# A change to a kernel

A Trainium2 kernel in raw Bass. Each change is traced through the code before it is run; then its result is given, and at the end why.

## The inputs

From the reference program:

~~~python
D_MODEL = 1024
BATCH = 1
SEQ = 512
DEPTH = 2
DEC_BATCH = 8
DEC_SEQ = 16
PAST_LEN = 512
CHUNK = 64
D_MIX = D_MODEL
H_A = 8
HEAD_DIM = 64
N_KV = 2
GROUP = H_A // N_KV
H_IDX = 8
D_IDX = 64
TOPK_MAX = 256
Q_BLOCK = 128
NUM_BUCKETS = 32
MAX_DISTANCE = 128
H_B = 4
DK_B = 64
DV_B = 64
C_CONV = 256
CONV_W = 31
D_FF = 2816
EPS = 1e-6
WIDTH_A = H_A * HEAD_DIM
WIDTH_B = H_B * DV_B
WIDTH_C = C_CONV
SPLIT_SIZES = (H_A * HEAD_DIM, N_KV * HEAD_DIM, N_KV * HEAD_DIM, H_IDX * D_IDX, D_IDX, H_IDX,
               H_B * DK_B, H_B * DK_B, H_B * DV_B, H_B * DV_B, 2 * C_CONV)
D_IN = sum(SPLIT_SIZES)
SPLIT_POINTS = tuple(int(v) for v in np.cumsum(SPLIT_SIZES)[:-1])
kernel_name = "hybrid_stream_dsa_hgrn2_conv_step"
_drawn_inputs = setup_inputs
def setup_inputs(seed: int = 0) -> dict:
    key = jax.random.key(seed)
    ks = jax.random.split(key, 32)
    f32 = jnp.float32
    nrm = lambda k, shape, scale: jax.random.normal(k, shape, f32) * scale
    gain = lambda k, shape: 1.0 + 0.05 * jax.random.normal(k, shape, f32)
    return {
        "x_prompt": nrm(ks[0], (BATCH, SEQ, D_MODEL), 1.0),
        "x_sample": nrm(ks[1], (DEC_BATCH, DEC_SEQ, D_MODEL), 1.0),
        "cache_attn_k": nrm(ks[2], (DEPTH, DEC_BATCH, PAST_LEN, N_KV, HEAD_DIM), 1.0),
        "cache_attn_v": nrm(ks[3], (DEPTH, DEC_BATCH, PAST_LEN, N_KV, HEAD_DIM), 1.0),
        "cache_idx_k": nrm(ks[4], (DEPTH, DEC_BATCH, PAST_LEN, D_IDX), 1.0),
        "state_hgrn": nrm(ks[5], (DEPTH, DEC_BATCH, H_B, DK_B, DV_B), 0.5),
        "state_conv": nrm(ks[6], (DEPTH, DEC_BATCH, CONV_W - 1, C_CONV), 0.5),
        "norm_ffn1": gain(ks[7], (DEPTH, 2, D_MODEL)),
        "ffn1_w_gate_up": nrm(ks[8], (DEPTH, D_MODEL, 2 * D_FF), D_MODEL ** -0.5),
        "ffn1_w_down": nrm(ks[9], (DEPTH, D_FF, D_MODEL), D_FF ** -0.5),
        "norm_mix": gain(ks[10], (DEPTH, 2, D_MODEL)),
        "w_in": nrm(ks[11], (DEPTH, D_MODEL, D_IN), D_MODEL ** -0.5),
        "w_out": nrm(ks[12], (DEPTH, D_MIX, D_MODEL), D_MIX ** -0.5),
        "rel_bias": nrm(ks[13], (NUM_BUCKETS, H_A), 0.5),
        "hgrn_lb_logits": nrm(ks[14], (DEPTH, H_B * DK_B), 1.0),
        "hgrn_gnorm": gain(ks[15], (DEPTH, DV_B)),
        "conv_w": nrm(ks[16], (DEPTH, CONV_W, C_CONV), CONV_W ** -0.5),
        "conv_b": nrm(ks[17], (DEPTH, C_CONV), 0.02),
        "conv_ln_g": gain(ks[18], (DEPTH, C_CONV)),
        "conv_ln_b": nrm(ks[19], (DEPTH, C_CONV), 0.02),
        "norm_ffn2": gain(ks[20], (DEPTH, 2, D_MODEL)),
        "ffn2_w_gate_up": nrm(ks[21], (DEPTH, D_MODEL, 2 * D_FF), D_MODEL ** -0.5),
        "ffn2_w_down": nrm(ks[22], (DEPTH, D_FF, D_MODEL), D_FF ** -0.5),
    }
def setup_inputs(seed=0):
    import zlib
    import numpy as np
    out = dict(_drawn_inputs(seed))
    spreads = {}
    factors = {'conv_ln_b': 2.763}
    for name, (base, spread) in spreads.items():
        noise = np.random.default_rng([zlib.crc32(name.encode()), seed]).standard_normal(out[name].shape)
        drawn = base * np.exp(spread * noise) if base else spread * noise
        out[name] = __import__('jax').numpy.asarray(drawn.astype(out[name].dtype))
    for name, factor in factors.items():
        out[name] = (out[name] * factor).astype(out[name].dtype)
    return out
~~~

## The kernel

This version passes the check below. Parts that the changes do not touch are left out, as marked.

~~~python
from contextlib import ExitStack
import concourse.bass as bass
from concourse import mybir
F32 = mybir.dt.float32
F32R = mybir.dt.float32r
I32 = mybir.dt.int32
ALU = mybir.AluOpType
ACT = mybir.ActivationFunctionType
DEPTH, D, DFF = 2, 1024, 2816
SEQ, NS, LS, PAST = 512, 8, 16, 512
TOK = SEQ + NS * LS
HALF = TOK // 2
KD = D // 128
KF = DFF // 128
KA_F, KB_F = 12, KF - 12
WSLOT = KD * 256
# ... lines 17 to 23 left out
LALL = PAST + LS
# ... lines 25 to 29 left out
NREL = 656
P_FFN1, P_PREV, P_MIX, P_MIXED, P_FFN2, P_FFN1D = 0, 8, 16, 24, 32, 40
P_TAP, P_CB, P_LNG, P_LNB, P_GN = 48, 48 + 2 * TAPS, 50 + 2 * TAPS, 52 + 2 * TAPS, 54 + 2 * TAPS
NPAR = P_GN + 1
C_ID, C_BLK, C_HEAD, C_BM = 0, 128, 256, 384
NCONST = 392
ARENA = 4 * WSLOT + 14 * TOK
def build(nc, ins, outs):
    stack = ExitStack()
    with stack:
# ... lines 40 to 42 left out
        def sem(name):
            s = stack.enter_context(nc.semaphore(name))
            all_sems.append(s)
            return s
# ... lines 47 to 57 left out
        hid = at("hid", [128, 2, KA_F, TOK], F32R, "proj")
# ... lines 59 to 66 left out
        ps = stack.enter_context(nc.psum_tensor("ps", [128, 8, 512], F32))
        mix = hf[:, 1]
        ident = cst[:, C_ID:C_ID + 128]
# ... lines 70 to 87 left out
        carve = Carve(4 * WSLOT)
# ... lines 89 to 102 left out
        stored = sem("stored")
        par_in = sem("par_in")
        y_zero = sem("y_zero")
        const_in, table_ready, table_out, ones_ready = (
            sem("const_in"), sem("table_ready"), sem("table_out"), sem("ones_ready"))
        lb_step, table_mm, x_in, lb_exp = sem("lb_step"), sem("table_mm"), sem("x_in"), sem("lb_exp")
# ... lines 109 to 115 left out
        with nc.Block() as block:
            @block.sync
            def _(sp):
                for dst, src in ((cst[:], ins["consts"]), (t_rel, ins["rel_bias"]),
                                 (t_hot, ins["bucket_hot"]), (t_lbe[:, 0:4], ins["lb"])):
                    sp.dma_start(dst, src).then_inc(const_in, 16)
                sp.dma_start(x[:], ins["x"]).then_inc(x_in, 16)
                sp.wait_ge(table_ready, 2)
                sp.dma_start(ins["table"], t_neg.unsqueeze(1).to_broadcast([8, 128, NREL])).then_inc(table_out, 16)
# ... lines 125 to 133 left out
            def _(act):
                for c in range(2):
                    act.wait_ge(table_mm, c + 1)
                    act.activation(t_neg[:, c * (NREL // 2):(c + 1) * (NREL // 2)], ps[0:8, c, 0:NREL // 2],
                                   ACT.Copy, scale=8.0).then_inc(table_ready, 1)
                act.wait_ge(lb_step, 3)
                act.activation(t_lbe[:, 0:4], t_lbe[:, 4:8], ACT.Exp).then_inc(lb_exp, 1)
# ... lines 141 to 186 left out
        w_in = [sem(f"w_in{j}") for j in range(2)]
        w_hi, w_lo = sem("w_hi"), sem("w_lo")
        used = sem("used")
        evac = sem("evac")
        FFN1, PROJ = 0, KF + 2 * KD
        OUTP = PROJ + 12
        FFN2 = OUTP + 4
        def load(sp, n, j, src, size=WSLOT):
            sp.dma_start(stage[:, j, 0:size], src).then_inc(w_in[j], 16)
        def load_pairs(sp, n0, count, src, size=WSLOT):
            with sp.Fori(0, count // 2) as i:
                for j in range(2):
                    sp.wait_ge(w_lo, i * 2 + (n0 + j - 1))
                    load(sp, n0, j, src(i, j), size)
# ... lines 201 to 203 left out
        def split_lo(dve, i, j, n0):
            dve.wait_ge(w_hi, i * 2 + (n0 + j + 1))
            dve.tensor_tensor(wr[:, j, 1], stage[:, j], wr[:, j, 0].bitcast(F32), ALU.subtract).then_inc(w_lo, 1)
# ... lines 207 to 210 left out
        def product_tile(pe, j, k, c, width, size, v, start, stop):
            at_ = k * size + 128 * c
            for a in range(2):
                mm = three(pe, ps[:, 4 * j + 2 * c + a, 0:HALF], lambda s: wr[:, j, s, at_:at_ + 128],
                           lambda t: v[:, t, k, a * HALF:(a + 1) * HALF], start, stop)
            return mm
        def pair_of_tiles(pe, i, j, n0, width=2, split=None):
            pe.wait_ge(w_lo, i * 2 + (n0 + j + 1))
            pe.wait_ge(evac, i * 2 + (n0 + j + 1))
            for k in range(KD):
                if split is not None:
                    pe.wait_ge(split, k + 1)
                for c in range(width):
                    mm = product_tile(pe, j, k, c, width, 256, hr, k == 0, k == KD - 1)
            mm.then_inc(used, 1)
# ... lines 226 to 230 left out
        class Lead:
            def __init__(self, tag, factor, post, pre):
                self.factor, self.post, self.pre = factor, post, pre
                (self.y_total, self.y_root, self.y_rsqrt, self.scaled, self.x_ready, self.hi, self.split,
                 self.squared, self.summed, self.total, self.root, self.rsqrt) = (sem(f"{tag}_{n}") for n in (
# ... lines 236 to 239 left out
            def pe_norm(self, pe):
                pe.wait_ge(self.summed, KD + 1)
                ones_sum(pe, 4, ssum, self.total)
                pe.wait_ge(self.root, 1)
            def act_root_y(self, act):
                act.wait_ge(self.y_total, 1)
                act.activation(halves(rs), ps[:, 0:2, 0:HALF], ACT.Sqrt, bias=EPS / self.factor ** 2,
                               scale=1.0 / (D * self.factor ** 2)).then_inc(self.y_root, 1)
            def act_part(self, act):
                self.act_root_y(act)
                for k in range(KD):
                    act.wait_ge(self.x_ready, k + 1)
                    act.activation(hr[:, 0, k], x[:, k], ACT.Identity,
                                   scale=par[:, self.pre + k:self.pre + k + 1]).then_inc(self.hi, 1)
# ... lines 254 to 256 left out
            def act_norm(self, act):
                act.wait_ge(self.total, 1)
                act.activation(halves(rs), ps[:, 4:6, 0:HALF], ACT.Sqrt, bias=EPS, scale=1.0 / D).then_inc(self.root, 1)
            def pool_part(self, pool):
                pool.wait_ge(self.y_total, 1)
                pool.memset(ssum, 0.0).then_inc(self.summed, 1)
                for k in range(KD):
# ... lines 264 to 276 left out
            def dve_part(self, dve):
                self.dve_start(dve)
                for s in range(KD + 2):
                    if s < KD:
                        self.dve_y(dve, s)
                    if 1 <= s <= KD:
# ... lines 283 to 294 left out
        def ffn(l, tag, n0, wgu, wd, lead, first, after, ahead):
            g_scaled, silu, hid_done, hid_hi, hid_ready, y_squared, y_summed = (
                sem(f"{tag}_{n}") for n in ("g_scaled", "silu", "hid_done", "hid_hi", "hid_ready", "y_squared",
# ... lines 298 to 301 left out
            NA, NB = KA_F + KD, KB_F + KD
            chunks = [(0, KA_F, n0, n0 + KA_F), (KA_F, KB_F, n0 + NA, n0 + NA + KB_F)]
            end = n0 + NA + NB
            def hid_view(i, j, s):
                return hid[:, s].rearrange("p (i j) n -> p i j n", j=2)[:, i, j, :]
            with nc.Block() as block:
                @block.sync
                def _(sp):
                    first(sp, lambda i, j: wgu_v[l, i, j])
                    load_pairs(sp, n0 + 4, KA_F - 4, lambda i, j: wgu_v[l, i + 2, j])
                    load_pairs(sp, chunks[0][3], KD, lambda i, j: wd_v[l, i, j][:, 0:KA_F * 128], KA_F * 128)
                    load_pairs(sp, chunks[1][2], KB_F, lambda i, j: wgu_v[l, i + KA_F // 2, j])
                    load_pairs(sp, chunks[1][3], KD, lambda i, j: wd_v[l, i, j][:, KA_F * 128:], KB_F * 128)
                    after(sp)
                @block.tensor
                def _(pe):
                    if n0 == 0:
                        pe.wait_ge(par_in, 16)
                    lead.pe_start(pe)
                    for f0, nf, gu, dn in chunks:
                        at0 = 0
                        if f0 == 0:
                            pair_of_tiles(pe, 0, 0, n0, split=lead.split)
                            lead.pe_norm(pe)
                            pair_of_tiles(pe, 0, 1, n0)
                            at0 = 1
# ... lines 328 to 341 stand in the diff
                        act.wait_ge(par_in, 16)
                        for j in range(2):
                            split_hi(act, 0, j, 0)
                    lead.act_part(act)
                    lead.act_norm(act)
                    for f0, nf, gu, dn in chunks:
                        with act.Fori(0, nf // 2) as i:
                            for j in range(2):
                                act.wait_ge(g_scaled, i * 2 + (f0 + j + 1))
                                act.activation(sg[:, 0], sg[:, 0], ACT.Silu).then_inc(silu, 1)
                                act.wait_ge(hid_done, i * 2 + (f0 + j + 1))
                                act.activation(hid_view(i, j, 0), sg[:, 1], ACT.Copy).then_inc(hid_hi, 1)
                                act.wait_ge(used, i * 2 + (gu + j + 1))
                                split_hi(act, i, j, gu + 2)
                        def down_tile(i, j, n, split):
                            act.wait_ge(evac, i * 2 + (dn + j + 3))
                            if f0:
                                act.wait_ge(y_summed, i * 2 + (j + 1))
                                act.activation(sqb[:, j], yv[:, i, j, :], ACT.Square).then_inc(y_squared, 1)
                            if split:
                                split_hi(act, i, j, n + 2)
                        last = bool(f0) and not ahead
                        with act.Fori(0, KD // 2 - last) as i:
                            for j in range(2):
                                down_tile(i, j, dn, True)
                        if last:
                            for j in range(2):
                                down_tile(KD // 2 - 1, j, dn, False)
                @block.gpsimd
                def _(pool):
# ... lines 372 to 377 left out
                    with pool.Fori(0, KD // 2) as i:
# ... lines 379 to 383 left out
                def _(dve):
                    if n0 == 0:
                        dve.wait_ge(par_in, 16)
                        dve.sem_inc(evac, 2)
# ... lines 388 to 392 left out
                    dve.sem_inc(hid_ready, 1)
                    for f0, nf, gu, dn in chunks:
                        with dve.Fori(0, nf // 2) as i:
                            for j in range(2):
                                dve.wait_ge(used, i * 2 + (gu + j + 1))
                                dve.wait_ge(hid_ready, i * 2 + (f0 + j + 1))
                                dve.tensor_tensor(halves(sg[:, 0]), ps[:, 4 * j:4 * j + 2, 0:HALF], rs2,
                                                  ALU.mult).then_inc(g_scaled, 1)
                                dve.tensor_tensor(halves(sg[:, 1]), ps[:, 4 * j + 2:4 * j + 4, 0:HALF], rs2,
                                                  ALU.mult).then_inc(evac, 1)
                                dve.wait_ge(evac, i * 2 + (gu + j + 3))
                                dve.wait_ge(silu, i * 2 + (f0 + j + 1))
                                dve.tensor_tensor(sg[:, 1], sg[:, 0], sg[:, 1], ALU.mult).then_inc(hid_done, 1)
                                dve.wait_ge(hid_hi, i * 2 + (f0 + j + 1))
                                dve.tensor_tensor(hid_view(i, j, 1), sg[:, 1], hid_view(i, j, 0).bitcast(F32),
                                                  ALU.subtract).then_inc(hid_ready, 1)
                                split_lo(dve, i, j, gu + 2)
                        def down_tile(i, j, split):
                            dve.wait_ge(used, i * 2 + (dn + j + 1))
                            src = ps[:, 4 * j:4 * j + 2, 0:HALF]
                            if f0 == 0:
                                dve.tensor_copy(halves(yv[:, i, j, :]), src).then_inc(evac, 1)
                            else:
                                dve.tensor_tensor(halves(yv[:, i, j, :]), halves(yv[:, i, j, :]), src,
                                                  ALU.add).then_inc(evac, 1)
                            if split:
                                split_lo(dve, i, j, dn + 2)
                        last = bool(f0) and not ahead
                        with dve.Fori(0, KD // 2 - last) as i:
                            for j in range(2):
                                down_tile(i, j, True)
                        if last:
                            for j in range(2):
                                down_tile(KD // 2 - 1, j, False)
        def projections(l, lead):
            w = ins["w_in"].rearrange("l (i j) p n -> l i j p n", j=2)
            pv = proj[:].rearrange("p (i j c) n -> p i j c n", j=2, c=2)
            NU = 12
            rs_read = sem("proj_rs_read")
            with nc.Block() as block:
                @block.sync
                def _(sp):
                    load_pairs(sp, PROJ + 4, NU - 4, lambda i, j: w[l, i + 2, j])
                    for j in range(2):
                        sp.wait_ge(w_lo, OUTP + j - 1)
                        load(sp, OUTP, j, ins["w_out"][l, j])
                @block.tensor
                def _(pe):
# ... lines 441 to 444 left out
                    with pe.Fori(0, NU // 2 - 2) as i:
                        for j in range(2):
                            pair_of_tiles(pe, i, j, PROJ + 2)
                    for j in range(2):
                        pair_of_tiles(pe, NU // 2 - 1, j, PROJ, 2 - j)
                @block.scalar
                def _(act):
                    lead.act_part(act)
                    lead.act_norm(act)
                    with act.Fori(0, NU // 2 - 1) as i:
                        for j in range(2):
                            act.wait_ge(used, i * 2 + (PROJ + j + 1))
# ... lines 457 to 461 left out
                def _(dve):
# ... lines 463 to 465 left out
                    with dve.Fori(0, NU // 2 - 1) as i:
                        for j in range(2):
                            dve.wait_ge(used, i * 2 + (PROJ + j + 1))
                            dve.tensor_tensor(halves(pv[:, i, j, 0, :]), ps[:, 4 * j:4 * j + 2, 0:HALF], rs2, ALU.mult)
                            dve.tensor_tensor(halves(pv[:, i, j, 1, :]), ps[:, 4 * j + 2:4 * j + 4, 0:HALF], rs2,
                                              ALU.mult).then_inc(evac, 1)
                            split_lo(dve, i, j, PROJ + 2)
                    dve.wait_ge(used, OUTP - 1)
                    dve.tensor_tensor(halves(pv[:, NU // 2 - 1, 0, 0, :]), ps[:, 0:2, 0:HALF], rs2, ALU.mult)
                    dve.tensor_tensor(halves(pv[:, NU // 2 - 1, 0, 1, :]), ps[:, 2:4, 0:HALF], rs2,
                                      ALU.mult).then_inc(evac, 1)
                    dve.wait_ge(used, OUTP)
                    dve.tensor_tensor(halves(pv[:, NU // 2 - 1, 1, 0, :]), ps[:, 4:6, 0:HALF], rs2,
                                      ALU.mult).then_inc(evac, 1)
        def output_projection(l):
            w = ins["w_out"]
            hi, split, squared, summed = (sem(f"outp_{n}") for n in ("mix_hi", "mix_split", "y_squared", "y_summed"))
            wgu = ins["wgu2"]
            yp = y.rearrange("p (s c) n -> p s c n", c=2)
            with nc.Block() as block:
                @block.sync
                def _(sp):
                    for s in (2, 3):
                        sp.wait_ge(w_lo, OUTP + s - 1)
                        load(sp, OUTP, s % 2, w[l, s])
                    for s in range(4):
                        sp.wait_ge(w_lo, FFN2 + s - 1)
# ... lines 493 to 498 left out
                def _(act):
# ... lines 500 to 503 left out
                    for s in range(4):
                        act.wait_ge(used, OUTP + s + 1)
                        split_hi(act, s // 2, s % 2, OUTP + 2)
                        act.wait_ge(evac, OUTP + s + 3)
# ... lines 508 to 520 left out
                def _(dve):
# ... lines 522 to 527 left out
                    for s in range(4):
                        dve.wait_ge(used, OUTP + s + 1)
# ... lines 530 to 532 left out
                        cp.then_inc(evac, 1)
                        split_lo(dve, s // 2, s % 2, OUTP + 2)
        def flat(view):
            return view.rearrange("p a n -> p (a n)")
# ... lines 537 to 548 left out
        def select_and_convolve(l):
            carve = Carve(kept, ARENA - 2048)
# ... lines 551 to 561 left out
            (tok_mm, vnew_mm, wall_mm, tok_ready, vnew_ready, wall_ready, kid_ready, logits, relu_done, weighed,
             mixed, barred, scored, topped, replaced, masks, ic_in, gate_sig, glu_ready, conv_in, padded,
             diag_ready, tap_done, conv_done, yc_ready, mean_mm, mean_ready, centred, csq_ready, cvar_mm, croot,
             crsqrt, cnorm, conv_out) = (
                sem(f"sel_{n}") for n in (
# ... lines 567 to 571 left out
            ic_in1, qis_ready, tabs_in = sem("sel_ic_in1"), sem("sel_qis_ready"), sem("sel_tabs_in")
# ... lines 573 to 577 left out
            with nc.Block() as block:
                @block.sync
                def _(sp):
                    sp.dma_start(wsel_mask, ins["wsel"]).then_inc(tabs_in, 16)
                    for g in range(2):
                        sp.dma_start(us[:, g, :, 0:TAPS - 1], ins["cb"][l, :, g]).then_inc(conv_in, 16)
                    for b in range(NS):
                        if b >= 2:
                            sp.wait_ge(logits, NIDX + b - 1)
                        sp.dma_start(icb[:, b % 2], ins["ic"][l, b]).then_inc(ic_sems[b % 2], 16)
# ... lines 588 to 590 left out
                    for hd in range(8):
                        sp.dma_start(toeps[16 * hd:16 * hd + 16, :],
                                     bass.AP(tensor=table.tensor, offset=hd * 128 * NREL + REL0 - PAST,
                                             ap=[[NREL - 1, 16], [1, LALL]])).then_inc(conv_out, 16)
                    sp.dma_start(rowsel, ins["rowsel"]).then_inc(conv_out, 16)
# ... lines 596 to 601 left out
                    sp.dma_start(outs["conv_s"][l], us[:, :, :, LS:]).then_inc(conv_out, 16)
                    sp.wait_ge(conv_out, 16 * 15)
                @block.gpsimd
                def _(pool):
# ... lines 606 to 614 left out
                    for g in range(2):
                        for w in range(TAPS):
# ... lines 617 to 620 left out
                            pool.tensor_scalar(dg[:, n % 8], ident, par[:, c:c + 1], None, ALU.mult).then_inc(diag_ready, 1)
# ... lines 622 to 630 left out
                def _(pe):
# ... lines 632 to 642 left out
                    for n, (t, hd) in enumerate(units):
                        keys, _ = keys_of(t)
# ... lines 645 to 656 left out
                    for b in range(NS + 1):
                        if b < NS:
                            q = 2 * (b % 2)
                            new = slice(SEQ + LS * b, SEQ + LS * b + LS)
                            pe.wait_ge(ic_sems[b % 2], 16 * (b // 2) + 16)
                            pe.wait_ge(relu_done, NIDX + max(b - 1, 0))
                            for r in (0, 64):
                                qs = qis[r:r + 64, b]
                                pe.matmul(ps[r:r + 64, q, :], qs, icb[r:r + 64, b % 2], start=True, stop=True)
                                mm = pe.matmul(ps[r:r + 64, q + 1, 0:LS], qs,
# ... lines 667 to 669 left out
                        if b > 0:
                            c = b - 1
                            pe.wait_ge(relu_done, NIDX + b)
                            pe.matmul(ps[:, 4, :], wall[:, c], rb[:, (NIDX + c) % 3, 0:PAST], start=(c == 0),
                                      stop=(c == NS - 1))
                            pe.matmul(ps[:, 5, 0:LS], wall[:, c], rb[:, (NIDX + c) % 3, PAST:], start=(c == 0),
# ... lines 676 to 679 left out
                    for g in range(2):
                        if g:
                            pe.wait_ge(yc_ready, 1)
                        for w in range(TAPS):
# ... lines 684 to 686 left out
                            pe.matmul(ps[:, 7, 0:NS * LS], dg[:, n % 8], us[:, g, :, w:w + LS], start=(w == 0),
# ... lines 688 to 701 left out
                def _(act):
# ... lines 703 to 706 left out
                    for n, (t, hd) in enumerate(units):
                        keys, _ = keys_of(t)
# ... lines 709 to 711 left out
                        act.activation(rb[:, n % 3, 0:keys], ps[:, n % 3, 0:keys], ACT.Relu).then_inc(relu_done, 1)
                    for g in range(2):
                        act.activation(proj[:, CG + g], proj[:, CG + g], ACT.Sigmoid).then_inc(gate_sig, 1)
                    for b in range(NS):
# ... lines 716 to 722 left out
                        act.activation(rb[:, n % 3], flat(ps[:, q:q + 2])[:, 0:LALL], ACT.Relu).then_inc(relu_done, 1)
                    for g in range(2):
                        act.wait_ge(tap_done, (g + 1) * TAPS)
                        act.activation(yc[:, g], flat(ps[:, 6:8])[:, 0:TOK], ACT.Identity,
                                       bias=par[:, P_CB + g:P_CB + g + 1]).then_inc(yc_ready, 1)
                    act.wait_ge(mean_mm, 1)
                    act.wait_ge(glu_ready, 4)
                    act.activation(halves(mean), ps[:, 0:2, 0:HALF], ACT.Copy, scale=1.0 / 256).then_inc(mean_ready, 1)
# ... lines 731 to 734 left out
                    act.activation(halves(crs), ps[:, 2:4, 0:HALF], ACT.Sqrt, bias=EPS, scale=1.0 / 256).then_inc(croot, 1)
                    for g in range(2):
                        act.wait_ge(cnorm, g + 1)
                        act.activation(mix[:, 6 + g], yc[:, g], ACT.Silu, bias=par[:, P_LNB + g:P_LNB + g + 1],
                                       scale=par[:, P_LNG + g:P_LNG + g + 1]).then_inc(conv_done, 1)
                @block.vector
                def _(dve):
# ... lines 742 to 746 left out
                    for a in range(2):
                        dve.tensor_copy(vnew[0:LS, 4 * a:4 * a + 4],
                                        ps[0:LS, 5 + a, :].rearrange("p (b n) -> p b n", b=4)).then_inc(vnew_ready, 1)
# ... lines 750 to 757 left out
                    for n, (t, hd) in enumerate(units):
                        keys, at = keys_of(t)
                        sc = msk[:, at:at + keys]
                        dve.wait_ge(relu_done, n + 1)
                        if hd == 0:
                            dve.tensor_scalar(sc, rb[:, n % 3, 0:keys], wi_t[:, t, 0:1], None, ALU.mult).then_inc(weighed, 1)
                        else:
                            dve.wait_ge(weighed, n)
                            dve.scalar_tensor_tensor(out=sc, in0=rb[:, n % 3, 0:keys], scalar=wi_t[:, t, hd:hd + 1],
                                                     in1=sc, op0=ALU.mult, op1=ALU.add).then_inc(weighed, 1)
                    dve.wait_ge(weighed, NIDX)
                    for t in range(1, NEW):
                        keys, at = keys_of(t)
                        dve.memset(msk[0:64, at + keys - 64:at + keys], BARRED).then_inc(barred, 1)
                    dve.wait_ge(mixed, NS)
                    dve.tensor_copy(msk_s, flat(ps[:, 4:6])[:, 0:LALL]).then_inc(barred, 1)
# ... lines 774 to 781 left out
                        for n, i in enumerate(live):
                            left = rows[i][1] - 8 * r
                            dve.wait_ge(topped, done + n + 1)
                            if left < 8:
                                dve.memset(top8[:, i, left:8], TAKEN).then_inc(topped, 1)
                                dve.wait_ge(topped, done + n + 2)
                            dve.match_replace(out=rows[i][0], in_to_replace=top8[:, i], in_values=rows[i][0],
                                              imm_value=TAKEN).then_inc(replaced, 1)
                    dve.wait_ge(replaced, 4 * (rounds - 1) + 1)
                    for sc in (msk[:, 128:], msk_s):
                        dve.tensor_scalar(sc, sc, TAKEN / 2, -MASKED, ALU.is_gt, ALU.mult).then_inc(masks, 1)
                    dve.wait_ge(croot, 1)
                    dve.reciprocal(crs, crs).then_inc(crsqrt, 1)
# ... lines 795 to 801 stand in the diff
            vcb = carve(3, 4, 128)
            qas = carve(NS, 64)
            low = carve(40)
            norm = carve(40)
            (bias_ready, s_done, low_ready, exp_done, recip_ready, p_ready, turned, pt_ready, pv_done, o_copied, kc_in0,
             kc_in1) = (sem(f"att_{n}") for n in (
                 "bias_ready", "s_done", "low_ready", "exp_done", "recip_ready", "p_ready", "turned", "pt_ready",
                 "pv_done", "o_copied", "cache_in0", "cache_in1"))
            qas_ready, levels_in = sem("att_qas_ready"), sem("att_levels_in")
            kc_sems = [kc_in0, kc_in1, sem("att_cache_in2")]
            NPU = 32
            units = [("p", t, hd) for t in range(NEW) for hd in range(8)] + [("s", b, 0) for b in range(NS)]
            NU = len(units)
            with nc.Block() as block:
                @block.sync
                def _(sp):
                    sp.dma_start(lvl[:], ins["levels"]).then_inc(levels_in, 16)
                    for b in range(NS):
                        if b >= 3:
                            sp.wait_ge(pv_done, NPU + b - 2)
                        sp.dma_start(kcb[:, b % 3], ins["kc"][l, b]).then_inc(kc_sems[b % 3], 16)
                        sp.dma_start(flat(vcb[:, b % 3]), ins["vc"][l, b]).then_inc(kc_sems[b % 3], 16)
                    sp.wait_ge(levels_in, 16)
                @block.gpsimd
                def _(pool):
                    for u, (kind, t, hd) in enumerate(units[:NPU]):
                        keys, at = keys_of(t)
                        if u >= 2:
                            pool.wait_ge(low_ready, u - 1)
                        pool.tensor_tensor(bm[:, u % 2, 0:keys], toep[:, hd, SEQ - keys:], msk[:, at:at + keys],
                                           ALU.add).then_inc(bias_ready, 1)
                def scores(pe, u):
                    kind, t, hd = units[u]
                    q = 2 * (u % 2)
                    if u >= 2:
                        pe.wait_ge(low_ready, u - 1)
                    if kind == "p":
                        r, g = 64 * (hd // 4), hd % 4
                        keys, _ = keys_of(t)
                        pe.matmul(ps[:, q, 0:keys], proj[r:r + 64, QA + g, 128 * t:128 * t + 128],
                                  proj[r:r + 64, KA, 0:keys], start=True, stop=True).then_inc(s_done, 1)
                        return
                    b = t
                    new = slice(SEQ + LS * b, SEQ + LS * b + LS)
                    pe.wait_ge(kc_sems[b % 3], 32 * (b // 3) + 32)
                    pe.wait_ge(qas_ready, 1)
                    for r in (0, 64):
                        qs = qas[r:r + 64, b]
                        pe.matmul(ps[r:r + 64, q, :], qs, kcb[r:r + 64, b % 3], start=True, stop=False,
                                  skip_group_check=True)
                        pe.matmul(ps[r:r + 64, q + 1, 0:LS], qs, proj[r:r + 64, KA, new], start=True, stop=False,
                                  skip_group_check=True)
                    pe.matmul(ps[:, q, :], rowsel[:, b], msk_s[:, 0:PAST], start=False, stop=True,
                              skip_group_check=True)
                    pe.matmul(ps[:, q + 1, 0:LS], rowsel[:, b], msk_s[:, PAST:], start=False, stop=True,
                              skip_group_check=True).then_inc(s_done, 1)
                def turn(pe, u):
                    kind, t, hd = units[u]
                    pe.wait_ge(p_ready, u + 1)
                    if u >= 2:
# ... lines 862 to 871 stand in the diff
                    pe.wait_ge(pt_ready, u + 1)
                    if kind == "p":
                        if hd == 0 and t:
                            pe.wait_ge(o_copied, t)
                        r, g = 64 * (hd // 4), hd % 4
                        for kt in range(t + 1):
                            mm = pe.matmul(ps[r:r + 64, 7, 128 * g:128 * g + 128], tok[:, kt, r:r + 64],
                                           pt[:, u % 2, 128 * kt:128 * kt + 128], start=(kt == 0), stop=(kt == t))
                        mm.then_inc(pv_done, 1)
                        return
                    b = t
                    if b == 0:
                        pe.wait_ge(o_copied, NEW)
                    for r in (0, 64):
                        o = ps[r:r + 64, 7, 64 * b:64 * b + 64]
                        for kt in range(4):
                            pe.matmul(o, vcb[:, b % 3, kt, r:r + 64], pt[:, u % 2, 128 * kt + r:128 * kt + r + 64],
                                      start=(kt == 0), stop=False)
                        mm = pe.matmul(o, vnew[0:LS, b, r:r + 64], ptn[0:LS, u % 2, r:r + 64], start=False, stop=True)
# ... lines 891 to 910 stand in the diff
                        keys = keys_of(t)[0] if kind == "p" else PAST
                        act.wait_ge(turned, u + 1)
                        if u >= 2:
                            act.wait_ge(pv_done, u - 1)
                        if kind == "s":
                            act.activation(ptn[0:LS, u % 2], ps[0:LS, 6, 128 * (u % 2):128 * (u % 2) + 128], ACT.Copy)
                        act.activation(pt[:, u % 2, 0:keys], ps[:, 4 + u % 2, 0:keys], ACT.Copy).then_inc(pt_ready, 1)
# ... lines 918 to 935 stand in the diff
                            src, bias = ps[:, 2 * (u % 2), 0:keys], bm[:, u % 2, 0:keys]
# ... lines 937 to 943 stand in the diff
                        kind, t, hd = units[u]
                        keys = keys_of(t)[0] if kind == "p" else LALL
# ... lines 946 to 960 stand in the diff
                    dve.wait_ge(pv_done, NU)
                    dve.tensor_copy(mix[:, 0:4, SEQ:].rearrange("p g (b i) -> p g b i", b=NS),
                                    ps[:, 7, :].rearrange("p (b g i) -> p g b i", b=NS, g=4)).then_inc(o_copied, 1)
        def recur(l):
            carve = Carve(1920, ARENA - 2048)
            f = carve(2, TOK)
            tots = {1: f}
            for m in (2, 4, 8, 16):
                tots[m] = carve(2, TOK // m)
            for m in (32, 64):
                tots[m] = carve(2, SEQ // m)
            kst = carve(5, 2, 128)
            states = carve(9, 2, 128)
            s0 = carve(NS, 2, 128)
            im = carve(2, NS, 128)
            o = carve(2, TOK)
            qp, kp, gate = proj[:, QB:QB + 2], proj[:, FB:FB + 2], proj[:, GB:GB + 2]
            sc = flat(proj[:, QA:QA + 4]).rearrange("p (t n) -> p t n", t=5)
            um = flat(proj[:, 0:4])[:, 0:2048].rearrange("p (b g n) -> p b g n", b=NS, g=2)
            snew = im.rearrange("p g b n -> p (g b n)").rearrange("p (b g n) -> p b g n", b=NS, g=2)
            osq = flat(proj[:, 0:4])[:, 0:2 * TOK].rearrange("p (g n) -> p g n", g=2)
            (s0_in, q_act, sig_f, sig_k, gate_act, lb_ready, f_ready, k_ready, level_mm, scored, folded_q, folded_k,
             folded_t, im_ready, kst_mm, kst_ready, u_mm, u_ready, state, new_scaled, new_ready, o_mm, o_copied,
             o_squared, osum_mm, oroot, orsqrt, o_normed, mixed, saved) = (sem(f"rec_{n}") for n in (
# ... lines 985 to 990 left out
            first = {m: min(n for n, (mm, _) in enumerate(prods) if mm == m) for m in levels}
# ... lines 992 to 995 left out
            with nc.Block() as block:
                @block.sync
                def _(sp):
                    sp.dma_start(s0.rearrange("p b g n -> p (b g n)"), ins["s0"][l]).then_inc(s0_in, 16)
# ... lines 1000 to 1012 left out
                def _(pe):
# ... lines 1014 to 1034 left out
                    for t in range(5):
                        for g in range(2):
                            mm = pe.transpose(ps[:, t, 128 * g:128 * g + 128], kp[:, g, 128 * t:128 * t + 128], ident)
# ... lines 1038 to 1056 left out
                    for n, t in enumerate((4, 0, 1, 2, 3)):
# ... lines 1058 to 1065 left out
                        for g in range(2):
# ... lines 1067 to 1072 left out
                            else:
                                for b in range(NS):
                                    pe.matmul(ps[:, bank, 128 * g + LS * b:128 * g + LS * b + LS], s0[:, b, g],
                                              qp[:, g, SEQ + LS * b:SEQ + LS * b + LS], start=start, stop=False,
# ... lines 1077 to 1092 left out
                def _(act):
                    act.activation(flat(f), flat(kp), ACT.Sigmoid).then_inc(sig_f, 1)
                    act.wait_ge(sig_f, 1)
                    act.activation(flat(kp), flat(kp), ACT.Sigmoid, scale=-1.0).then_inc(sig_k, 1)
                    act.activation(flat(qp), flat(qp), ACT.Silu).then_inc(q_act, 1)
                    act.activation(flat(gate), flat(gate), ACT.Silu).then_inc(gate_act, 1)
# ... lines 1099 to 1103 left out
                    for n, t in enumerate((4, 0, 1, 2, 3)):
                        act.wait_ge(o_mm, n + 1)
                        src = ps[:, n % 4, 0:256].rearrange("p (g n) -> p g n", g=2)
                        act.activation(osq[:, :, 128 * t:128 * t + 128], src, ACT.Square).then_inc(o_squared, 1)
                        act.activation(o[:, :, 128 * t:128 * t + 128], src, ACT.Copy).then_inc(o_copied, 1)
                    act.wait_ge(osum_mm, 1)
                    act.activation(f.rearrange("p g (a n) -> p (g a) n", a=2), ps[:, 4:8, 0:HALF], ACT.Sqrt, bias=EPS,
                                   scale=1.0 / 64).then_inc(oroot, 1)
                @block.vector
                def _(dve):
# ... lines 1114 to 1123 left out
                    def keep_scores(i, m, at, k):
# ... lines 1125 to 1127 left out
                        src = ps[:, b0:b0 + 2, 0:256].rearrange("p a (g i) -> p a g i", g=2)
# ... lines 1129 to 1131 left out
                        else:
                            dve.wait_ge(scored, at + k - 4)
                            dve.copy_predicated(dst, lvl[:, i - 1:i].unsqueeze(1).to_broadcast([128, 2, 2, 128]),
                                                src).then_inc(scored, 1)
                    for i, m in enumerate(levels):
# ... lines 1137 to 1141 left out
                        if m == 0:
                            dve.wait_ge(f_ready, 2)
                            dve.tensor_tensor(flat(qp), flat(qp), flat(f), ALU.mult).then_inc(folded_q, 1)
# ... lines 1145 to 1197 left out
                    dve.reciprocal(flat(f), flat(f)).then_inc(orsqrt, 1)
# ... lines 1199 to 1204 left out
                    dve.tensor_tensor(flat(mix[:, 4:6]), flat(o), flat(gate), ALU.mult).then_inc(mixed, 1)
# ... lines 1206 to 1211 left out
        with nc.Fori(0, DEPTH) as l:
            def open_layer(sp, gate_up):
                sp.dma_start(par[:], ins["params"][l]).then_inc(par_in, 16)
                for j in range(2):
                    load(sp, FFN1, j, gate_up(0, j))
                for j in range(2):
                    sp.wait_ge(w_lo, j + 1)
# ... lines 1219 to 1231 left out
        with nc.Block() as block:
            @block.sync
            def _(sp):
                sp.dma_start(par[:], ins["params"][DEPTH]).then_inc(par_in, 16)
# ... lines 1236 to 1238 left out
                sp.wait_ge(stored, 16 * KD)
# ... lines 1240 to 1254 left out
def _constants(np):
    ident = np.eye(128)
# ... lines 1257 to 1279 left out
def kernel(**inputs):
# ... lines 1281 to 1310 left out
    before = np.concatenate([gains[5][:1], gains[5]], 0)
# ... lines 1312 to 1318 left out
    kc = v["cache_attn_k"].reshape(DEPTH, NS, PAST, 128).transpose(0, 1, 3, 2)
    vc = v["cache_attn_v"].reshape(DEPTH, NS, 4, 128, 128).transpose(0, 1, 3, 2, 4)
# ... lines 1321 to 1339 left out
    args, ins, outs = {}, {}, {}
    for name, a in arrays.items():
        args[f"in_{name}"] = np.ascontiguousarray(a)
        dt = _mybir.dt.from_np(args[f"in_{name}"].dtype)
        ins[name] = nc.dram_tensor(f"in_{name}", args[f"in_{name}"].shape, dt, kind="ExternalInput").ap()
    ins["table"] = nc.dram_tensor("bias_table", (8, 128, NREL), _mybir.dt.float32, kind="Internal").ap()
    for name, shape in shapes.items():
        outs[name] = nc.dram_tensor(f"out_{name}", shape, _mybir.dt.float32, kind="ExternalOutput").ap()
# ... lines 1348 to 1364 left out
~~~

## The check

Each version is built for the chip and then run in the instruction-level simulator with its race detector on. The run must end, and the outputs must be finite and agree with the reference within bounds. A version can fail by a data race, a semaphore race, a deadlock, NaN or inf, wrong values, a read of memory that it has not written, or a refusal by the build. The simulator fills memory that was never written with NaN and refuses most reads of bytes that still belong to an earlier tile. The race detector takes semaphore waits and drains, with what follows from them, as order. Queue order serves between TensorE's matmuls and transposes, except in the row-tile case below; on another engine it does not order a compute instruction's write after an earlier compute instruction's read, whatever the distance. It also counts as data races, when nothing orders them, two engines on one PSUM bank and 32-partition quadrant, reads included; two matmuls from different row tiles of one tiling mode into one bank and quadrant; and two Pool instructions in which different Q7 cores both read or both write the same 16 partitions, the cores being counted from each operand's start partition. A wait on an engine's compute instruction covers its earlier compute instructions. Most reads of SBUF or PSUM bytes last written under another tensor's name are refused, padding included.

## Change 1, to the kernel above

~~~diff
--- before.py
+++ after.py
@@ -328,14 +328,20 @@
                         with pe.Fori(0, nf // 2 - at0) as i:
                             for j in range(2):
                                 pair_of_tiles(pe, i, j, gu + 2 * at0)
-                        pe.wait_ge(hid_ready, f0 + nf + 1)
-                        with pe.Fori(0, KD // 2) as i:
+                        def down_tile(i, j, first=False):
+                            pe.wait_ge(w_lo, i * 2 + (dn + j + 1))
+                            pe.wait_ge(evac, i * 2 + (dn + j + 1))
+                            for k in range(nf):
+                                if first and k >= nf - 2:
+                                    pe.wait_ge(hid_ready, f0 + k + 2)
+                                mm = product_tile(pe, j, k, 0, 1, 128, hid, k == 0, k == nf - 1)
+                            mm.then_inc(used, 1)
+                        pe.wait_ge(hid_ready, f0 + nf - 1)
+                        down_tile(0, 0, True)
+                        down_tile(0, 1)
+                        with pe.Fori(1, KD // 2) as i:
                             for j in range(2):
-                                pe.wait_ge(w_lo, i * 2 + (dn + j + 1))
-                                pe.wait_ge(evac, i * 2 + (dn + j + 1))
-                                for k in range(nf):
-                                    mm = product_tile(pe, j, k, 0, 1, 128, hid, k == 0, k == nf - 1)
-                                mm.then_inc(used, 1)
+                                down_tile(i, j)
                 @block.scalar
                 def _(act):
                     if n0 == 0:
@@ -795,7 +801,7 @@
         def attend(l):
             carve = Carve(kept, ARENA - 2048)
             bm = carve(2, 512)
-            pb = carve(2, LALL)
+            pb = carve(3, LALL)
             pt = carve(2, 512)
             ptn = carve(2, 128)
             kcb = carve(3, PAST)
@@ -862,10 +868,10 @@
                         pe.wait_ge(pt_ready, u - 1)
                     for kt in range(t + 1 if kind == "p" else 4):
                         mm = pe.transpose(ps[:, 4 + u % 2, 128 * kt:128 * kt + 128],
-                                          pb[:, u % 2, 128 * kt:128 * kt + 128], ident)
+                                          pb[:, u % 3, 128 * kt:128 * kt + 128], ident)
                     if kind == "s":
                         pe.wait_ge(pt_ready, u)
-                        mm = pe.transpose(ps[0:LS, 6, 128 * (u % 2):128 * (u % 2) + 128], pb[:, u % 2, PAST:], ident)
+                        mm = pe.transpose(ps[0:LS, 6, 128 * (u % 2):128 * (u % 2) + 128], pb[:, u % 3, PAST:], ident)
                     mm.then_inc(turned, 1)
                 def values(pe, u):
                     kind, t, hd = units[u]
@@ -891,20 +897,20 @@
                     mm.then_inc(pv_done, 1)
                 @block.tensor
                 def _(pe):
-                    for u in range(NU + 2):
+                    for u in range(NU + 3):
                         if u < NU:
                             scores(pe, u)
-                        if 1 <= u <= NU:
-                            turn(pe, u - 1)
-                        if u >= 2:
-                            values(pe, u - 2)
+                        if 2 <= u < NU + 2:
+                            turn(pe, u - 2)
+                        if u >= 3:
+                            values(pe, u - 3)
                 @block.scalar
                 def _(act):
                     def exps(u):
                         kind, t, hd = units[u]
                         keys = keys_of(t)[0] if kind == "p" else LALL
                         act.wait_ge(low_ready, u + 1)
-                        act.activation(pb[:, u % 2, 0:keys], pb[:, u % 2, 0:keys], ACT.Exp, scale=-1.0,
+                        act.activation(pb[:, u % 3, 0:keys], pb[:, u % 3, 0:keys], ACT.Exp, scale=-1.0,
                                        bias=low[:, u:u + 1], accum_out=norm[:, u:u + 1]).then_inc(exp_done, 1)
                     def copies(u):
                         kind, t, hd = units[u]
@@ -918,18 +924,18 @@
                     act.activation(qas.rearrange("p b (h i) -> p b h i", h=4),
                                    proj[:, QA:QA + 4, SEQ:].rearrange("p h (b i) -> p b h i", b=NS),
                                    ACT.Copy).then_inc(qas_ready, 1)
-                    for u in range(NU + 1):
+                    for u in range(NU + 2):
                         if u < NU:
                             exps(u)
-                        if u >= 1:
-                            copies(u - 1)
+                        if u >= 2:
+                            copies(u - 2)
                 @block.vector
                 def _(dve):
                     def lowest(u):
                         kind, t, hd = units[u]
                         dve.wait_ge(s_done, u + 1)
-                        if u >= 2:
-                            dve.wait_ge(turned, u - 1)
+                        if u >= 3:
+                            dve.wait_ge(turned, u - 2)
                         if kind == "p":
                             keys, _ = keys_of(t)
                             dve.wait_ge(bias_ready, u + 1)
@@ -937,7 +943,7 @@
                         else:
                             keys = LALL
                             src, bias = flat(ps[:, 2 * (u % 2):2 * (u % 2) + 2])[:, 0:keys], toeps
-                        dve.tensor_tensor_reduce(out=pb[:, u % 2, 0:keys], in0=src, in1=bias, scale=-0.125,
+                        dve.tensor_tensor_reduce(out=pb[:, u % 3, 0:keys], in0=src, in1=bias, scale=-0.125,
                                                  scalar=3.0e38, op0=ALU.add, op1=ALU.min,
                                                  accum_out=low[:, u:u + 1]).then_inc(low_ready, 1)
                     def normalise(u):
@@ -946,15 +952,15 @@
                         dve.wait_ge(exp_done, u + 1)
                         dve.reciprocal(norm[:, u:u + 1], norm[:, u:u + 1]).then_inc(recip_ready, 1)
                         dve.wait_ge(recip_ready, u + 1)
-                        dve.tensor_scalar(pb[:, u % 2, 0:keys], pb[:, u % 2, 0:keys], norm[:, u:u + 1], None,
+                        dve.tensor_scalar(pb[:, u % 3, 0:keys], pb[:, u % 3, 0:keys], norm[:, u:u + 1], None,
                                           ALU.mult).then_inc(p_ready, 1)
                     for u in range(NU + 1):
                         if u < NU:
                             lowest(u)
                         if u >= 1:
                             normalise(u - 1)
-                        if u >= 3 and (u - 3) % 8 == 7 and (u - 3) < NPU:
-                            t = (u - 3) // 8
+                        if u >= 4 and (u - 4) % 8 == 7 and (u - 4) < NPU:
+                            t = (u - 4) // 8
                             dve.wait_ge(pv_done, 8 * t + 8)
                             dve.tensor_copy(mix[:, 0:4, 128 * t:128 * t + 128],
                                             ps[:, 7, :].rearrange("p (g i) -> p g i", g=4)).then_inc(o_copied, 1)
~~~

### Trace

1. Hunks, in order.
 - FFN `pe`: the down product gets a local `down_tile`. The first tile is peeled with graded `hid_ready` waits, the second is peeled too, then `Fori(1, KD // 2)`. Touches `hid`, `wr`, PSUM banks 0, 1, 4, 5, and `hid_ready`, `w_lo`, `evac`, `used`.
 - `pb = carve(3, LALL)` instead of 2; later carves move by 528 words.
 - `turn`: reads `pb[:, u % 3]`.
 - PE loop: `range(NU + 3)`, `turn(u - 2)`, `values(u - 3)`.
 - `exps`: `pb[:, u % 3]`.
 - ACT loop: `range(NU + 2)`, `copies(u - 2)`.
 - `lowest`: waits `turned` at u - 2 from u = 3 on, writes `pb[:, u % 3]`.
 - `normalise`: `u % 3`; the prompt output copy moves from u - 3 to u - 4.

2. FFN hunk: can PE read a `hid` tile before it is written? `dve.sem_inc(hid_ready, 1)` gives a base of 1, and each gate-up tile adds 1, so tile k of a chunk is complete at f0 + k + 2. Chunk 0 (f0 = 0, nf = 12): the opening wait is 11, covering k = 0..9; k = 10 waits 12 and k = 11 waits 13. Chunk 1 (f0 = 12, nf = 10): the wait at 21 covers k = 0..7, then 22 and 23. The high half is covered because DVE waits `hid_hi` before the `hid_ready` increment. Every read is covered.

3. Same hunk, PSUM and weights. `down_tile(0, 0)` writes banks 0 and 1 after `evac` >= dn + 1. With the base of 2, that is the evacuation of unit dn - 2, which used banks 0..3. DVE may still read banks 4..7 for unit dn - 1, which are different banks. The weights of slot 0 are covered by `w_lo` >= dn + 1. `down_tile(0, 1)` waits for dn + 2 on both. DVE's last gate-up tile needs only `used` of units already issued, so the graded waits can be met. The loop from 1 continues with dn + 3 and upward. `first` as a parameter shadows the outer function only inside `down_tile`. This hunk closes.

4. `pb` space: growth is 528 * 4 = 2112 bytes per partition. The attend carves sum to 1024 + 1584 + 1024 + 256 + 1536 + 1536 + 512 + 40 + 40 = 7552 words, but `kept` is in a left-out line, so the total cannot be formed.

5. `pb` reuse: `lowest(u)` overwrites slot u % 3, last used by unit u - 3. `turn(u - 3)` brings `turned` to u - 2, exactly the new wait, and that turn waited `p_ready`, hence the exp and the normalise. For u = 3 the wait is 1, which is `turn(0)`, issued in PE trip 2. No race.

6. PSUM of attend. `turn(v)` rewrites bank 4 + v % 2 after `pt_ready` >= v - 1, i.e. `copies(v - 2)`. For sample units, bank 6 waits `pt_ready` >= v, i.e. `copies(v - 1)`. `copies(v - 1)` runs in ACT trip v + 1, and it needs `turned` >= v from PE trip v + 1, one trip before `turn(v)` in trip v + 2. `pt` and `ptn` are guarded by `pv_done` >= u - 1. These hold.

7. Does the shifted output copy meet the new `values` position? Unit 8 is `values(8)` in PE trip 11, waiting `o_copied` >= 1. The DVE copy for t = 0 has u - 4 = 7, so u = 11; it first runs `lowest(11)`, whose `scores(11)` precedes `values(8)` in that trip, and needs `turned` >= 9 from PE trip 10. `pv_done` >= 8 comes from `values(7)` in trip 10. So it is met. For t = 3 the copy is at u = 35, inside `range(41)`, before `values(32)` needs `o_copied` = 4.

8. The cache ring depends on `values` too, although no hunk touches it. Sync: `if b >= 3: sp.wait_ge(pv_done, NPU + b - 2)`, then both loads into slot b % 3. PE in `scores`: `pe.wait_ge(kc_sems[b % 3], 32 * (b // 3) + 32)`. Does the value that the load awaits still come before the scores that await the load?
 - Sample b = 0, 1, 2 (u = 32, 33, 34): thresholds are 32 on three semaphores, met by unconditional loads.
 - b = 3 is u = 35. `scores(35)` waits `kc_sems[0]` >= 64. The load of b = 0 gave 2 * 16 = 32; the other 32 come only from the loads of b = 3.
 - Those loads wait `pv_done` >= 32 + 3 - 2 = 33. Each `values` call adds one, so the 33rd increment is `values(32)`.
 - Under the new loop `values(u - 3)` is `values(32)` at u = 35, placed after `scores(35)` and `turn(33)` in the same trip. Before trip 35 the last one issued is `values(31)` in trip 34, so `pv_done` is at most 32.

9. Can anything break this cycle? PE runs its stream in order: the Trainium skill's TensorE page says matmuls stay in program order, and only weight loads are pulled ahead; a semaphore wait at the head of `scores(35)` stops what follows. No other printed line increments `pv_done` or `kc_sems[0]`: their increments are in `values` and in the cache loads. Before the change `values(u - 2)` put `values(32)` in trip 34, ahead of `scores(35)`, so the three-slot ring sufficed; the extra pipeline stage uses up that slack.

10. Consequence on the other engines: DVE stops in `lowest(35)` on `s_done` >= 36, ACT in `exps(35)` on `low_ready` >= 36, sync on `pv_done` >= 33. PE waits for the load and the load waits for PE.

11. Weighing. The FFN peeling, the `pb` rotation and the output copies are ordered by the waits found. The cycle at sample b = 3 is present on every schedule in the first layer, while space is undetermined. The forecast is that the run stops with PE at `scores(35)` and never ends.

Verdict before the run: it deadlocks (chance of passing: 3 in 100).

### Result

The version deadlocked.

~~~text
DeadlockException: Deadlock detected!
simulate(): machine quiescent with 7 timeline(s) still parked — deadlock:
  Core 0: SP waits for PE, PE waits for SP.
  The program has branches, so an instruction said to be still to come may never run.
  Core 0: SP is stuck at I-8587 (FusedRegOps, just before kernel.py:828): att_pv_done (Sem194) is 32 and must be >= 33. PE I-4148 (Matmult, kernel.py:884) adds 1 on each pass of its loop, and PE is stuck in that loop at I-4493; 39 more instructions would add to it.
  Core 0: PE is stuck at I-4493 (EventSemaphore, just before kernel.py:856): att_cache_in0 (Sem196) is 32 and must be >= 64. SP I-4021 (DMACopy, kernel.py:828) adds 16 on each pass of its loop, and SP is stuck in that loop at I-8587; 5 more instructions would add to it.
  Core 0: DVE is stuck at I-5169 (EventSemaphore, just before kernel.py:946): att_s_done (Sem187) is 35 and must be >= 36. PE I-4137 (Matmult, kernel.py:847) adds 1 on each pass of its loop, and PE is stuck in that loop at I-4493; 39 more instructions would add to it.
  Core 0: PL is stuck at I-5225 (EventSemaphore, just before kernel.py:1014): barrier_Pool_Activation_PE_DVE_SP_gather (Sem96) is 0 and must be >= 4. SP I-2100 (Drain) adds 1 on each pass of its loop, and SP is stuck in that loop at I-8587; 35 more instructions would add to it.
  Core 0: ACT is stuck at I-4853 (Activation, kernel.py:913): att_low_ready (Sem188) is 35 and must be >= 36. DVE I-8660 (ISA, kernel.py:946) adds 1 on each pass of its loop, and DVE is stuck in that loop at I-5169; 39 more instructions would add to it.
~~~

## Trying a fix

Step 8 found this fault. SP's `att_pv_done`, 32 against 33, lacks `values(32)`; PE's `att_cache_in0`, 32 against 64, stops `scores(35)` ahead of it. Sample values must precede the scores whose load they release. The t = 3 output copy must then come before `lowest(35)`.

~~~diff
--- before.py
+++ after.py
@@ -899,9 +899,11 @@
                 def _(pe):
                     for u in range(NU + 3):
+                        if u >= NPU + 3:
+                            values(pe, u - 3)
                         if u < NU:
                             scores(pe, u)
                         if 2 <= u < NU + 2:
                             turn(pe, u - 2)
-                        if u >= 3:
+                        if 3 <= u < NPU + 3:
                             values(pe, u - 3)
                 @block.scalar
@@ -960,6 +962,6 @@
                         if u >= 1:
                             normalise(u - 1)
-                        if u >= 4 and (u - 4) % 8 == 7 and (u - 4) < NPU:
-                            t = (u - 4) // 8
+                        if u >= 3 and (u - 3) % 8 == 7 and (u - 3) < NPU:
+                            t = (u - 3) // 8
                             dve.wait_ge(pv_done, 8 * t + 8)
                             dve.tensor_copy(mix[:, 0:4, 128 * t:128 * t + 128],
~~~

In trip 35 `values(32)` now raises `pv_done` to 33 before `scores(35)` waits for the load, and later samples follow alike. It needs `copies(32)` from ACT trip 34 and `o_copied` of 4, which DVE trip 34 gives after `values(31)`. Prompt copies likewise wait only for the same PE trip. No space or semaphore is added. The remaining risk is a race hidden behind the deadlock, in left-out lines. Chance of passing: 88 in 100.

The patched version passed the check.

The pass confirms the repaired cycle and settles that the moved sample values and output copy run together; neither was tested alone, and the patched version was not run on a chip. It cures the fault. It gives up the output copy's shift to u - 4 and, for samples from trip 35, some overlap: `scores(u)` now queues behind `copies(u - 3)`, hence behind `exps(u - 1)`. Separate waits and semaphores for keys and values could avoid that; this was not tried.

## Why change 1 failed

The rule comes from the code: a wait holds back every later instruction of its engine, so the step that frees a ring slot must stand before the wait for that slot's refill on the same engine. The cycle is in the semaphore program itself, so a chip would hang too (not run).

The trace in hindsight. Step 8 decided it, with step 9 ruling out another source for either semaphore; step 10 named the DVE and ACT stops that the message prints. Step 4 left the space total open because `kept` is in a left-out line; the failing version was built and ran, which settles it, and the patched version adds no space. The patched version leaves the FFN peeling and the `pb` rotation untouched, so its pass supports steps 2, 3 and 5 as far as the simulator goes. Step 7's position at u - 4 fits the failing order of `values`; the patched version moves the copy back to u - 3, so its pass does not test that step.

To carry over. When a stage is added to a software pipeline, recount every ring whose refill waits on the delayed stage, including rings that the diff does not touch: the releasing step must come before the step that awaits the refill on the same engine.
